# Two-layer encoder: neighbourhood attention, long convolution, gating and product-key experts

A Trainium2 kernel in raw Bass, and a series of changes to it. Each change is traced through the code, then its result is given.

Each of the `DEPTH` = 2 layers streams 328 weight tiles through a `ring` of 4 slots that the SP queue fills. ScalarE splits off the high part of each tile, GpSimd and VectorE subtract it to get the low part, and TensorE forms three products per contraction from the high and low parts. Counting semaphores order the engines: `ring_full`, `hi_ready`, `lo_ready` and `tile_done` carry a tile from load to use, and `Signal.at` gives the threshold for a layer. After the norm, the projections feed attention and the convolution, whose gated sum is projected back before the experts are scored and routed. In the routing halves VectorE builds one-hot operands and weights `experts`, while TensorE alternates routing matmuls with expert tiles and finally accumulates the output in `bank[4]` to `bank[7]`.

## The inputs

The reference program's inputs, by name, type and shape:

~~~text
x: float32 [1, 256, 1024]
norm1_g: float32 [2, 1024]
w_in: float32 [2, 1024, 5120]
gate_b: float32 [2, 2, 1024]
na_q_g: float32 [2, 64]
na_k_g: float32 [2, 64]
na_rpb: float32 [2, 8, 15, 31]
hy_conv_w: float32 [2, 3, 1536]
hy_conv_b: float32 [2, 1536]
hy_w1: float32 [2, 33, 64]
hy_b1: float32 [2, 64]
hy_freq: float32 [2, 64]
hy_w2: float32 [2, 64, 64]
hy_b2: float32 [2, 64]
hy_w3: float32 [2, 64, 1024]
hy_bias: float32 [2, 512]
w_up_na: float32 [2, 512, 1024]
w_up_hy: float32 [2, 512, 1024]
w_out: float32 [2, 1024, 1024]
norm2_g: float32 [2, 1024]
peer_wq: float32 [2, 1024, 2048]
peer_subkeys: float32 [2, 8, 2, 128, 128]
peer_u: float32 [2, 16384, 1024]
peer_v: float32 [2, 16384, 1024]
~~~

## The kernel

This version passes the check below. Parts that the changes do not touch are left out, as marked.

~~~python
import math
from contextlib import ExitStack
import numpy as np
import concourse.bass as bass
from concourse import mybir
from concourse.alu_op_type import AluOpType as ALU
P = 128
D = 1024
S = 256
DEPTH = 2
GRID_W = 64
ROWS = S // GRID_W
NH = 8
HD = 64
KR_MAX = 8
KW = 16
HW = 512
BANDS = 16
POS = 1 + 2 * BANDS
FFN = 64
PH = 8
NK = 128
TOPK = 16
EPS = 1e-6
KT = D // P
TT = S // P
RING = 4
HT = D // 2
T_QK, T_V, T_HY, T_GATE = 0, 8, 12, 24
T_UP, T_OUT, T_WQ, T_U = 40, 48, 56, 72
T_VT = T_U + NK
TILES = T_VT + NK
GROUPS = TILES // RING
AHEAD = 2
ROUTED = 52
HALF = NK // 2
TOK = S // HALF
C_G1, C_G2, C_GB, C_QG, C_KG, C_CW, C_CB = 0, 8, 16, 32, 33, 34, 70
N_COLS = 82
# ... lines 40 to 43 left out
ACT = mybir.ActivationFunctionType
AX = mybir.AxisListType.X
POOL_TILES = T_U + HALF + AHEAD
LOWEST = -3.0e38
MAGIC = 1.5 * 2.0 ** 23
TWO_PI_HI = 6.28125
TWO_PI_LO = 2.0 * math.pi - TWO_PI_HI
PI_BELOW = 3.1415925
class Signal:
    def __init__(self, sem, per_layer):
        self.sem, self.per_layer = sem, per_layer
    def at(self, layer, count):
        return layer * self.per_layer + count
def encoder_kernel(nc, x_in, stream, subkeys, cols, ffn_cols, w1_in, w2_in, w3_in, skip_in, rpb_in,
                   pos_in, dft_in, decay_in, mask_in, mats_in, iota_in, out):
    ctx = ExitStack()
    with ctx:
        def sb(name, shape, dt=F32):
            return ctx.enter_context(nc.sbuf_tensor(name, shape, dt))
        def sem(name):
            return ctx.enter_context(nc.semaphore(name))
        def sig(name, per_layer):
            return Signal(sem(name), per_layer)
# ... lines 67 to 92 left out
        bank = [ctx.enter_context(nc.psum_tensor(f"bank{i}", [P, 512], F32)) for i in range(8)]
# ... lines 94 to 120 left out
        gates = part(61, 16, S)
        h1, h2, arg, turns = part(61, S), part(62, S), part(63, S), part(64, S)
        w3 = part(65, 2, HW)
        w3_sd = part(69, 2, HW)
        w1 = part(73, FFN)
        w2 = part(73.25, FFN)
        ffn_col = part(73.5, 4)
        bias = part(77, NH, TT, S)
        scores = part(93, 2, TT, S)
# ... lines 130 to 177 left out
        ffn_done = sig("ffn_done", 2)
        arg_ready = sig("arg_ready", 2)
        sin_done = sig("sin_done", 2)
        tile_copied = sig("tile_copied", 52)
        v_ready = sig("v_ready", 2)
        ss_done = sig("ss_done", 4)
# ... lines 184 to 228 left out
        def _(sp):
            def load(n, slot):
                sp.dma_start(ring[:, slot, :], stream[bass.ds(n, 1), :, :].rearrange("a p n -> (a p) n")
                             ).then_inc(ring_full[slot].sem, 16)
            def refill(turn, slot):
                for half in range(2):
                    sp.wait_ge(lo_ready[half].sem, turn * RING + (slot + 1 - RING))
                load(turn * RING + slot, slot)
            def layer_loads(l):
                at = bass.ds(l, 1)
                def small(signal, dst, src):
                    sp.dma_start(dst, src).then_inc(signal.sem, 16)
                def offsets(r):
                    qt, p0 = r // 2, (r % 2) * GRID_W
                    small(tables_in, bias[p0:p0 + GRID_W, :, qt, :].rearrange("c h (k n) -> c h k n", k=ROWS),
                          rpb_in[at, :, :, ROWS - 1 - r:2 * ROWS - 1 - r, :].rearrange("a c h k n -> (a c) h k n"))
                sp.wait_ge(trunk_in.sem, trunk_in.at(l, 1))
                small(net_in, w1[0:POS, :], w1_in[at].rearrange("a p n -> (a p) n"))
                small(net_in, pos[0:POS, :], pos_in)
                small(net_in, ffn_col[0:FFN, 0:3], ffn_cols[at].rearrange("a p n -> (a p) n"))
                small(net_in, w2[0:FFN, :], w2_in[at].rearrange("a p n -> (a p) n"))
                small(net_in, w3[0:FFN, :, :], w3_in[at].rearrange("a p b n -> (a p) b n"))
# ... lines 251 to 273 left out
            sp.wait_ge(stored, 16)
        def low_parts(eng, l, i, tile, halves=(0, 1)):
            for half in halves:
                eng.wait_ge(hi_ready.sem, hi_ready.at(l, i * (2 * RING) + (2 * tile + half + 1)))
                part_ = 2 * (tile % AHEAD) + half
                eng.tensor_tensor(w_lo[:, part_, :], ring[:, tile % RING, half * HT:(half + 1) * HT],
                                  w_hi[:, part_, :].bitcast(F32), ALU.subtract).then_inc(lo_ready[half].sem, 1)
        @block.gpsimd
        def _(pool):
            with pool.Fori(0, DEPTH) as l:
                turns_ = POOL_TILES // RING
                with pool.Fori(0, turns_) as i:
                    pool.wait_ge(layer_chain, l + 1)
                    for s in range(RING):
                        low_parts(pool, l, i, s)
                for s in range(POOL_TILES % RING):
                    low_parts(pool, l, 0, turns_ * RING + s)
                with pool.Fori(0, HALF // RING - 1) as i:
                    for s in range(RING):
                        low_parts(pool, l, i, POOL_TILES + s, [1])
                for n in range(POOL_TILES + HALF - RING, T_VT + AHEAD):
                    low_parts(pool, l, 0, n, [1])
                def expert_low(i, n):
                    pool.wait_ge(e_hi_ready.sem, e_hi_ready.at(l, i * RING + (n + 1)))
                    pool.tensor_tensor(e_lo[:, n % AHEAD, :], experts[:, bass.ds(i * RING + n, 1), :].rearrange(
                        "p a t -> p (a t)"), e_hi[:, n % AHEAD, :].bitcast(F32), ALU.subtract
                        ).then_inc(e_lo_ready.sem, 1)
                def v_low(i, n):
                    expert_low(i, n + AHEAD)
                    low_parts(pool, l, i, T_VT + n + AHEAD, [1])
                for n in range(AHEAD):
                    expert_low(0, n)
# ... lines 306 to 308 left out
                for n in range(HALF - RING, HALF):
                    if n == HALF - AHEAD:
                        low_parts(pool, l, 0, T_VT + n + AHEAD, [1])
                        expert_low(0, n + AHEAD)
                    else:
                        v_low(0, n)
                with pool.Fori(0, HALF // RING - 1) as i:
# ... lines 316 to 320 left out
        def _(act):
            steps = [0]
            def high_parts(l, i, tile):
                slot = ring_full[tile % RING]
                act.wait_ge(slot.sem, slot.at(l, i * 16 + 16 * (tile // RING + 1)))
                if tile >= AHEAD:
                    act.wait_ge(tile_done.sem, tile_done.at(l, i * RING + (tile + 1 - AHEAD)))
                for half in range(2):
                    nc.scalar.activation(w_hi[:, 2 * (tile % AHEAD) + half, :],
                                         ring[:, tile % RING, half * HT:(half + 1) * HT], ACT.Copy
                                         ).then_inc(hi_ready.sem, 1)
# ... lines 332 to 335 left out
            with act.Fori(0, DEPTH) as l:
                n_split = [0]
                def split_next():
                    n = n_split[0]
                    n_split[0] += 1
                    high_parts(l, 0, n)
                act.drain()
                act.sem_clear(act_chain)
                def link(ins):
                    steps[0] += 1
                    ins.then_inc(act_chain, 1)
                    act.wait_ge(act_chain, steps[0])
                def root(tmp, src, done):
                    nc.scalar.activation(tmp[:, 0, :], src, ACT.Sqrt, bias=eps_col[:, :]).then_inc(done, 1)
                def load_table(function):
                    nc.scalar.activation(table_dummy[:, :], eps_col[:, :], function)
                def tile_wait(tile):
                    assert n_split[0] == tile + AHEAD
                    split_next()
                def copy_tile(tile, m, dst):
                    tile_wait(tile)
                    nc.scalar.activation(dst, bank[m % 4][:, 0:S], ACT.Copy).then_inc(tile_copied.sem, 1)
                def square(n, b):
                    two = slice(2 * b, 2 * b + 2)
                    nc.scalar.activation(squares[:, two, :], xT[:, two, :], ACT.Square).then_inc(sq_ready.sem, 1)
                def norm_root(n):
                    load_table(ACT.Sqrt)
                    act.wait_ge(ms_done.sem, ms_done.at(l, n))
                    root(norm_tmp, bank[3][:, 0:S], root_ready.sem)
                def norm_high(n):
                    for b in range(KT // 2):
                        act.wait_ge(h_made.sem, h_made.at(l, (n - 1) * (KT // 2) + b + 1))
                        nc.scalar.activation(act_hi[:, 2 * b:2 * b + 2, :], hT[:, 2 * b:2 * b + 2, :], ACT.Copy
                                             ).then_inc(h_hi_ready.sem, 1)
# ... lines 370 to 377 left out
                for m in range(8):
                    tile_wait(T_QK + m)
                    nc.scalar.activation(qk_raw[:, m, :], bank[m % 4][:, 0:S], ACT.Copy)
                    nc.scalar.activation(qk_sq[:, m, :], bank[m % 4][:, 0:S], ACT.Square
                                         ).then_inc(tile_copied.sem, 1)
                def qk_roots(n):
                    act.wait_ge(ss_done.sem, ss_done.at(l, n + 1))
                    if n:
                        act.wait_ge(qk_ready.sem, qk_ready.at(l, n))
                    root(qk_tmp, bank[4 + n % 2][:, :], qk_root.sem)
                def hyena_in(n):
                    copy_tile(T_HY + n, 8 + n, u_pad[:, n, 1:S + 1])
                def sine(n, dst):
                    act.wait_ge(arg_ready.sem, arg_ready.at(l, n))
                    nc.scalar.activation(dst[0:FFN, :], arg[0:FFN, :], ACT.Sin).then_inc(sin_done.sem, 1)
                qk_roots(0)
                tile_wait(T_V)
# ... lines 395 to 413 left out
                def gate(m):
                    tile_wait(T_GATE + m)
                    nc.scalar.activation(gates[:, m, :], bank[m % 4][:, 0:S], ACT.Tanh, scale=0.5,
                                         bias=half_gate_b[:, m:m + 1]).then_inc(tile_copied.sem, 1)
                def head_exp(h):
                    act.wait_ge(scores_ready.sem, scores_ready.at(l, h + 1))
                    for qt in range(TT):
                        last = nc.scalar.activation(probs[:, h % 2, qt, :], scores[:, h % 2, qt, :], ACT.Exp,
                                                    bias=soft[:, h % 2, 0, qt:qt + 1],
                                                    accum_out=soft[:, h % 2, 1, qt:qt + 1])
                        if qt == 0:
                            link(last)
                    last.then_inc(exp_done.sem, 1)
                head_exp(0)
                head_exp(1)
# ... lines 429 to 452 left out
                with act.Fori(0, (T_U - T_WQ) // RING) as w:
                    for s in range(RING):
                        high_parts(l, w, T_WQ + s + AHEAD)
                        nc.scalar.activation(q2T[:, bass.ds(w * RING + s, 1), :].rearrange("p a t -> p (a t)"),
                                             bank[s % 4][:, 0:S], ACT.Copy).then_inc(tile_copied.sem, 1)
                for n in range(8):
                    tt, g = n // 4, n % 4
                    act.wait_ge(score_done.sem, score_done.at(l, n + 1))
                    nc.scalar.activation(s_all[:, tt, g * 512:(g + 1) * 512], bank[4 + g][:, :], ACT.Copy
                                         ).then_inc(score_copied.sem, 1)
                def gelus(first, count):
                    with act.Fori(0, count // RING) as i:
                        for s in range(RING):
                            high_parts(l, i, T_U + first + s + AHEAD)
                            nc.scalar.activation(experts[:, bass.ds(i * RING + (first + s), 1), :].rearrange(
                                "p a t -> p (a t)"), bank[s % 2][:, 0:S], ACT.Gelu_apprx_tanh
                                ).then_inc(gelu_done.sem, 1)
# ... lines 470 to 477 left out
                def expert_high(i, n):
                    nc.scalar.activation(e_hi[:, n % AHEAD, :], experts[:, bass.ds(i * RING + n, 1), :].rearrange(
                        "p a t -> p (a t)"), ACT.Copy).then_inc(e_hi_ready.sem, 1)
# ... lines 481 to 488 left out
                def v_parts(i, n):
                    act.wait_ge(tile_done.sem, tile_done.at(l, i * RING + (T_VT + n + 1)))
                    expert_high(i, n + AHEAD)
                    high_parts(l, i, T_VT + n + AHEAD)
# ... lines 493 to 495 left out
                for n in range(HALF - RING, HALF):
                    if n == HALF - AHEAD:
                        high_parts(l, 0, T_VT + n + AHEAD)
                        act.wait_ge(g_used.sem, g_used.at(l, 2 * HALF))
                        expert_high(0, n + AHEAD)
                    else:
                        v_parts(0, n)
                with act.Fori(0, HALF // RING - 1) as i:
# ... lines 504 to 508 left out
        def _(dve):
            count = [0]
            V = nc.vector
# ... lines 512 to 519 left out
            with dve.Fori(0, DEPTH) as l:
                dve.drain()
                dve.sem_clear(dve_chain)
                def link(ins):
                    count[0] += 1
                    ins.then_inc(dve_chain, 1)
                    dve.wait_ge(dve_chain, count[0])
                def refine(tmp, src):
                    y0, t, y = tmp[:, 1, :], tmp[:, 0, :], tmp[:, 2, :]
                    link(V.reciprocal(y0, tmp[:, 0, :]))
                    link(V.scalar_tensor_tensor(t, y0, -0.5, y0, ALU.mult, ALU.mult))
                    link(V.scalar_tensor_tensor(t, src, EPS, t, ALU.add, ALU.mult))
                    link(V.scalar_tensor_tensor(y, t, 1.5, y0, ALU.add, ALU.mult))
                def norm(n, gain):
                    dve.wait_ge(root_ready.sem, root_ready.at(l, n))
                    refine(norm_tmp, bank[3][:, 0:S])
                    first = (n - 1) * (KT // 2)
                    for b in range(KT // 2 + 1):
                        if b < KT // 2:
                            for k in (2 * b, 2 * b + 1):
                                ins = V.scalar_tensor_tensor(hT[:, k, :], xT[:, k, :], col[:, gain + k:gain + k + 1],
                                                             norm_tmp[:, 2, :], ALU.mult, ALU.mult)
                            ins.then_inc(h_made.sem, 1)
                        if b:
                            dve.wait_ge(h_hi_ready.sem, h_hi_ready.at(l, first + b))
                            two = slice(2 * b - 2, 2 * b)
                            V.tensor_tensor(act_lo[:, two, :], hT[:, two, :], act_hi[:, two, :].bitcast(F32),
                                            ALU.subtract).then_inc(h_ready.sem, 1)
                def two_parts(src, k, n):
                    link(V.tensor_copy(act_hi[:, k:k + n, :], src))
                    return V.tensor_tensor(act_lo[:, k:k + n, :], src, act_hi[:, k:k + n, :].bitcast(F32),
                                           ALU.subtract)
                def sine_argument(n, b):
                    f = slice(0, FFN)
                    dve.wait_ge(ffn_done.sem, ffn_done.at(l, n))
                    link(V.tensor_scalar(arg[f, :], bank[6 - n][f, 0:S], ffn_col[f, b:b + 1], ffn_col[f, 1:2],
                                         ALU.add, ALU.mult))
                    link(V.tensor_scalar(turns[f, :], arg[f, :], 1.0 / (2.0 * math.pi), MAGIC, ALU.mult, ALU.add))
                    link(V.tensor_scalar(turns[f, :], turns[f, :], MAGIC, None, ALU.subtract))
                    link(V.scalar_tensor_tensor(arg[f, :], turns[f, :], -TWO_PI_HI, arg[f, :], ALU.mult, ALU.add))
                    link(V.scalar_tensor_tensor(arg[f, :], turns[f, :], -TWO_PI_LO, arg[f, :], ALU.mult, ALU.add))
                    V.tensor_scalar(arg[f, :], arg[f, :], PI_BELOW, -PI_BELOW, ALU.min, ALU.max
                                    ).then_inc(arg_ready.sem, 1)
                V.tensor_copy(col[:, :], all_cols[:, bass.ds(l, 1), :].rearrange("p a n -> p (a n)"))
                V.tensor_scalar(half_gate_b[:, :], all_cols[:, bass.ds(l, 1), C_GB:C_GB + 16].rearrange(
                    "p a n -> p (a n)"), 0.5, None, ALU.mult)
                V.memset(u_pad[:, :, 0:1], 0.0)
                V.memset(u_pad[:, :, S + 1:S + 2], 0.0).then_inc(setup_done.sem, 1)
                norm(1, C_G1)
                dve.wait_ge(net_in.sem, net_in.at(l, net_in.per_layer))
                f = slice(0, FFN)
                V.tensor_tensor(w3_sd[f, 0, :], w3[f, 0, :], w3[f, 1, :], ALU.add)
                V.tensor_tensor(w3_sd[f, 1, :], w3[f, 0, :], w3[f, 1, :], ALU.subtract
                                ).then_inc(w3_ready.sem, 1)
                def normalise_qk(n):
                    dve.wait_ge(qk_root.sem, qk_root.at(l, n + 1))
                    refine(qk_tmp, bank[4 + n % 2][:, :])
                    gain = C_QG if n < 2 else C_KG
                    V.scalar_tensor_tensor(qk_n[:, 2 * n:2 * n + 2, :].rearrange("p a t -> p (a t)"),
                                           qk_raw[:, 2 * n:2 * n + 2, :].rearrange("p a t -> p (a t)"),
                                           col[:, gain:gain + 1], qk_tmp[:, 2, :], ALU.mult, ALU.mult
                                           ).then_inc(qk_ready.sem, 1)
                sine_argument(1, 0)
                normalise_qk(0)
                dve.wait_ge(sin_done.sem, sin_done.at(l, 1))
                sine_argument(2, 2)
                for n in range(1, 4):
# ... lines 587 to 601 left out
                def conv(n):
                    dve.wait_ge(tile_copied.sem, tile_copied.at(l, 8 + n + 1))
                    w = C_CW + 3 * n
                    link(V.tensor_scalar(u[:, n, :], u_pad[:, n, 1:S + 1], col[:, w + 1:w + 2],
# ... lines 606 to 610 left out
                def head_scores(h):
                    dve.wait_ge(scores_done.sem, scores_done.at(l, h + 1))
                    link(V.scalar_tensor_tensor(scores[:, h % 2, :, :].rearrange("p a t -> p (a t)"),
                                                bank[4 + h % 2][:, :], HD ** -0.5,
                                                bias[:, h, :, :].rearrange("p a t -> p (a t)"),
                                                ALU.mult, ALU.add))
                    V.tensor_reduce(soft[:, h % 2, 0, :], scores[:, h % 2, :, :], AX, ALU.max, negate=True
                                    ).then_inc(scores_ready.sem, 1)
# ... lines 619 to 643 left out
                def times_spectrum(f):
                    re, im = (bank[6], bank[7]) if f == 0 else (bank[4], bank[5])
                    dve.wait_ge(zf_done.sem, zf_done.at(l, f + 1))
                    if f:
# ... lines 648 to 655 left out
                def gated_attention(m):
                    dve.wait_ge(tile_done.sem, tile_done.at(l, T_UP + m // 2 + 1))
                    V.scalar_tensor_tensor(merged[:, m, :], gates[:, m, :], 1.0, bank[m % 4][:, 0:S],
                                           ALU.add, ALU.mult).then_inc(up_used.sem, 1)
                def gated_hyena(m):
                    dve.wait_ge(tile_done.sem, tile_done.at(l, T_UP + 4 + m // 2 + 1))
                    link(V.scalar_tensor_tensor(prod[:, m % 2, 0:S], gates[:, 8 + m, :], 1.0, bank[m % 4][:, 0:S],
                                                ALU.add, ALU.mult))
                    V.tensor_tensor(merged[:, m, :], merged[:, m, :], prod[:, m % 2, 0:S], ALU.add
                                    ).then_inc(up_used.sem, 1)
                def merged_parts(k):
                    dve.wait_ge(up_used.sem, up_used.at(l, 8 + k + 2))
                    two_parts(merged[:, k:k + 2, :], k, 2).then_inc(merged_split.sem, 1)
# ... lines 669 to 701 left out
                    def step(ins):
                        taken[0] += 1
                        ins.then_inc(route_chain, 1)
                        dve.wait_ge(route_chain, taken[0])
# ... lines 706 to 768 left out
                def one_hots(half, i, n):
                    tokens = bass.ds(i * (RING * TOK) + n * TOK, TOK)
                    def over_keys(c, n_keys):
                        return slotT[:, c, tokens].unsqueeze(1).to_broadcast([P, n_keys, TOK])
                    V.tensor_tensor(onehot_j[:, n % 2, :, :], iota_t[:, half * HALF:(half + 1) * HALF, :],
                                    over_keys(1, HALF), ALU.is_equal).then_inc(onehot_chain, 1)
                    V.tensor_tensor(onehot_i[:, n % 2, :, :], iota_t[:, :, :], over_keys(0, NK), ALU.is_equal)
                    built[0] += 1
                    dve.wait_ge(onehot_chain, built[0])
                    V.tensor_tensor(weighted_j[:, n % 2, :, :, :],
                                    onehot_j[:, n % 2, :, :].unsqueeze(1).to_broadcast([P, 3, HALF, TOK]),
                                    slotT[:, 2:5, tokens].unsqueeze(2).to_broadcast([P, 3, HALF, TOK]),
                                    ALU.mult).then_inc(onehot_ready.sem, 1)
                def weight_experts(half, i, n):
                    if n % RING == 0:
                        dve.wait_ge(gelu_done.sem, gelu_done.at(l, (half + 1) * HALF))
                    dve.wait_ge(g_done.sem, g_done.at(l, i * RING + (half * HALF + n + 1)))
                    tokens = bass.ds(i * (RING * TOK) + n * TOK, TOK)
                    w = experts[:, half * HALF:(half + 1) * HALF, tokens]
                    V.tensor_tensor(w, w, bank[2 + n % 2][:, 0:TOK * HALF].rearrange("p (t j) -> p j t", t=TOK),
                                    ALU.mult).then_inc(g_used.sem, 1)
                built = [0]
                dve.drain()
                dve.sem_clear(onehot_chain)
                dve.wait_ge(lo_ready[0].sem, lo_ready[0].at(l, POOL_TILES))
                one_hots(0, 0, 0)
                one_hots(0, 0, 1)
                for half in range(2):
                    with dve.Fori(0, HALF // RING - 1) as i:
                        dve.drain()
                        dve.sem_clear(onehot_chain)
                        built = [0]
                        for s in range(RING):
                            low_parts(V, l, i, POOL_TILES + half * HALF + s, [0])
                            weight_experts(half, i, s)
                            one_hots(half, i, s + 2)
                    dve.drain()
                    dve.sem_clear(onehot_chain)
                    built = [0]
                    for n in range(HALF - RING, HALF):
                        if n < HALF - 1:
                            low_parts(V, l, 0, POOL_TILES + half * HALF + n, [0])
                        weight_experts(half, 0, n)
                        if n == HALF - 1:
                            low_parts(V, l, 0, POOL_TILES + half * HALF + n, [0])
                        if n + 2 < HALF:
                            one_hots(half, 0, n + 2)
                        elif half == 0:
                            one_hots(1, 0, n + 2 - HALF)
                with dve.Fori(0, HALF // RING - 1) as i:
                    for s in range(RING):
                        low_parts(V, l, i, T_VT + HALF + s + AHEAD, [0])
                for n in range(TILES - RING + AHEAD, TILES):
                    low_parts(V, l, 0, n, [0])
                V.drain().then_inc(layer_chain, 1)
                dve.wait_ge(acc_closed.sem, acc_closed.at(l, 1))
                for b in range(4):
                    V.tensor_tensor(xT[:, 2 * b:2 * b + 2, :].rearrange("p a t -> p (a t)"), bank[4 + b][:, :],
                                          xT[:, 2 * b:2 * b + 2, :].rearrange("p a t -> p (a t)"), ALU.add
                                    ).then_inc(trunk_in.sem, 1)
        @block.tensor
        def _(pe):
            T = nc.tensor
            with pe.Fori(0, DEPTH) as l:
                def parts_ready(i, tile, half):
                    pe.wait_ge(lo_ready[half].sem, lo_ready[half].at(l, i * RING + (tile + 1)))
                def weights(part_, tile, k):
                    return part_[:, 2 * (tile % AHEAD) + k // 4, (k % 4) * P:(k % 4 + 1) * P]
                def product(out_, tile, j, k, start, stop):
                    T.matmul(out_, weights(w_hi, tile, j), act_hi[:, k, :], start=start, stop=False,
                             skip_group_check=True)
                    T.matmul(out_, weights(w_hi, tile, j), act_lo[:, k, :], start=False, stop=False,
                             skip_group_check=True)
                    return T.matmul(out_, weights(w_lo, tile, j), act_hi[:, k, :], start=False, stop=stop,
                                    skip_group_check=True)
                def contract(out_, i, tile, wait=None):
                    for k in range(KT):
                        if k % 4 == 0:
                            parts_ready(i, tile, k // 4)
                        if wait is not None:
                            wait(k)
                        ins = product(out_, tile, k, k, k == 0, k == KT - 1)
                    return ins
                def trunk_part(n):
                    def wait(k):
                        if k % 2 == 0:
                            pe.wait_ge(h_ready.sem, h_ready.at(l, (n - 1) * (KT // 2) + k // 2 + 1))
                    return wait
                def project(tile, m, wait=None):
                    if m >= 4:
                        pe.wait_ge(tile_copied.sem, tile_copied.at(l, m - 3))
                    contract(bank[m % 4][:, 0:S], 0, tile, wait=wait).then_inc(tile_done.sem, 1)
                def mean_square(n, b):
                    pe.wait_ge(sq_ready.sem, sq_ready.at(l, (n - 1) * (KT // 2) + b + 1))
                    for k in (2 * b, 2 * b + 1):
                        ins = T.matmul(bank[3][:, 0:S], mean_all, squares[:, k, :], start=(k == 0),
                                       stop=(k == KT - 1), skip_group_check=True)
                    if b == KT // 2 - 1:
                        ins.then_inc(ms_done.sem, 1)
                def qk_mean_square(n):
                    pe.wait_ge(tile_copied.sem, tile_copied.at(l, 2 * n + 2))
                    T.matmul(bank[4 + n % 2][:, :], mean_head, qk_sq[:, 2 * n:2 * n + 2, :].rearrange(
                        "p a t -> p (a t)"), start=True, stop=True).then_inc(ss_done.sem, 1)
                pe.wait_ge(consts_in, 48)
                for b in range(KT // 2):
                    mean_square(1, b)
                for m in range(8):
                    project(T_QK + m, m, trunk_part(1) if m == 0 else None)
                pe.wait_ge(net_in.sem, net_in.at(l, net_in.per_layer))
                qk_mean_square(0)
                T.matmul(bank[5][0:FFN, 0:S], w1[0:POS, :], pos[0:POS, :], start=True, stop=True
                         ).then_inc(ffn_done.sem, 1)
                for n in range(4):
                    for half in range(2):
                        parts_ready(0, T_V + n, half)
                        k, part_ = 2 * n + half, 2 * (n % AHEAD) + half
                        for tt in range(TT):
                            tokens = slice(tt * P, (tt + 1) * P)
                            T.matmul(bank[6 + tt][:, :], act_hi[:, k, tokens], w_hi[:, part_, :],
                                     start=(k == 0), stop=False)
                            T.matmul(bank[6 + tt][:, :], act_hi[:, k, tokens], w_lo[:, part_, :],
                                     start=False, stop=False)
                            ins = T.matmul(bank[6 + tt][:, :], act_lo[:, k, tokens], w_hi[:, part_, :],
                                           start=False, stop=(k == KT - 1))
                    ins.then_inc(tile_done.sem, 1)
                    if n == 2:
                        pe.wait_ge(arg_ready.sem, arg_ready.at(l, 1))
                        pe.wait_ge(sin_done.sem, sin_done.at(l, 1))
                        pe.wait_ge(qk_ready.sem, qk_ready.at(l, 1))
                        qk_mean_square(1)
                        T.matmul(bank[4][0:FFN, 0:S], w2[0:FFN, :], h1[0:FFN, :], start=True, stop=True
                                 ).then_inc(ffn_done.sem, 1)
                project(T_HY, 8)
                pe.wait_ge(arg_ready.sem, arg_ready.at(l, 2))
                qk_mean_square(2)
                project(T_HY + 1, 9)
                pe.wait_ge(qk_ready.sem, qk_ready.at(l, 2))
                qk_mean_square(3)
                for n in range(2, 5):
                    project(T_HY + n, 8 + n)
                pe.wait_ge(sin_done.sem, sin_done.at(l, 2))
                pe.wait_ge(w3_ready.sem, w3_ready.at(l, 1))
                pe.wait_ge(qk_ready.sem, qk_ready.at(l, 4))
                pe.wait_ge(v_ready.sem, v_ready.at(l, 2))
                for n in range(4):
                    sd, tt = n // TT, n % TT
                    T.matmul(bank[4 + n][:, :], h2[0:FFN, tt * P:(tt + 1) * P], w3_sd[0:FFN, sd, :],
                             start=True, stop=True).then_inc(taps_done.sem, 1)
                for n in range(5, 8):
                    project(T_HY + n, 8 + n)
                pe.wait_ge(filters_ready.sem, filters_ready.at(l, 4))
                pe.wait_ge(tables_in.sem, tables_in.at(l, tables_in.per_layer))
                for n in range(4):
                    ri, f = n // TT, n % TT
                    for k in range(TT):
                        ins = T.matmul(bank[4 + n][:, :], dft[:, ri, k, f * P:(f + 1) * P], filters[:, ri, k, :],
                                       start=(k == 0), stop=(k == TT - 1))
                    ins.then_inc(spec_done.sem, 1)
                def head_scores(h):
                    r0, m = (h % 2) * HD, h // 2
                    if h >= 2:
# ... lines 930 to 969 left out
                def up(n, wait=None):
                    for j in (0, 1):
                        m = 2 * n + j
                        if m < 4:
                            pe.wait_ge(tile_copied.sem, tile_copied.at(l, 36))
                        else:
                            pe.wait_ge(up_used.sem, up_used.at(l, m - 3))
                        parts_ready(0, T_UP + n, j)
                        for k in range(4):
                            if wait is not None:
                                wait(k)
                            first = 4 * (n // 4)
                            ins = product(bank[m % 4][:, 0:S], T_UP + n, 4 * j + k, first + k, k == 0, k == 3)
                    ins.then_inc(tile_done.sem, 1)
                pe.wait_ge(attn_split.sem, attn_split.at(l, 1))
                up(0)
                pe.wait_ge(zt_ready.sem, zt_ready.at(l, TT))
                for f in range(TT):
                    for ri in range(2):
                        b = (bank[6], bank[7])[ri] if f == 0 else (bank[4], bank[5])[ri]
                        for k in range(TT):
                            ins = T.matmul(b[:, :], dft[:, ri, k, f * P:(f + 1) * P], z_tok[:, k, :],
# ... lines 992 to 1004 left out
                up(4, lambda k: pe.wait_ge(hyena_ready.sem, hyena_ready.at(l, k + 1)))
                for n in range(5, 8):
                    up(n)
                for k0 in (0, 4):
                    for m in range(2):
                        parts_ready(0, T_OUT + m, k0 // 4)
                        for k in range(k0, k0 + 4):
                            if m == 0 and k % 2 == 0:
                                pe.wait_ge(merged_split.sem, merged_split.at(l, k // 2 + 1))
                            ins = product(bank[4 + m][:, 0:S], T_OUT + m, k, k, k == 0, k == 7)
                        if k0:
                            ins.then_inc(tile_done.sem, 1)
                for m in range(2, 8):
                    if m >= 4:
                        pe.wait_ge(out_used.sem, out_used.at(l, m - 3))
                    contract(bank[4 + m % 4][:, 0:S], 0, T_OUT + m).then_inc(tile_done.sem, 1)
                    if m in (3, 5):
                        mean_square(2, m // 2 - 1)
                mean_square(2, 2)
                mean_square(2, 3)
                for s in range(RING):
                    contract(bank[s % 4][:, 0:S], 0, T_WQ + s, wait=trunk_part(2) if s == 0 else None
                             ).then_inc(tile_done.sem, 1)
                with pe.Fori(1, (T_U - T_WQ) // RING) as w:
                    for s in range(RING):
                        pe.wait_ge(tile_copied.sem, tile_copied.at(l, w * RING + (36 + s - 3)))
                        contract(bank[s % 4][:, 0:S], w, T_WQ + s).then_inc(tile_done.sem, 1)
                pe.wait_ge(tile_copied.sem, tile_copied.at(l, 52))
                pe.wait_ge(subk_in.sem, subk_in.at(l, 16))
                for n in range(8):
                    tt, g = n // 4, n % 4
                    if n >= 4:
                        pe.wait_ge(score_copied.sem, score_copied.at(l, n - 3))
                    for c in range(4):
                        m = 4 * g + c
                        ins = T.matmul(bank[4 + g][:, c * P:(c + 1) * P], q2T[:, m, tt * P:(tt + 1) * P],
                                       subk[:, m, :], start=True, stop=True)
                    ins.then_inc(score_done.sem, 1)
                def u_tile(i, s, first):
                    if first + s >= 2:
                        pe.wait_ge(gelu_done.sem, gelu_done.at(l, i * RING + (first + s - 1)))
                    contract(bank[s % 2][:, 0:S], i, T_U + first + s).then_inc(tile_done.sem, 1)
                def routing_weights(i, s, half):
                    pe.wait_ge(onehot_ready.sem, onehot_ready.at(l, i * RING + (half * HALF + s + 1)))
                    for t in range(TOK):
                        for c in range(3):
                            ins = T.matmul(bank[2 + s % 2][:, t * HALF:(t + 1) * HALF], onehot_i[:, s % 2, :, t],
                                           weighted_j[:, s % 2, c, :, t], start=(c == 0), stop=(c == 2))
                    ins.then_inc(g_done.sem, 1)
                def v_tile(i, s, first):
                    pe.wait_ge(e_lo_ready.sem, e_lo_ready.at(l, i * RING + (first + s + 1)))
                    tile = T_VT + first + s
                    for ct in range(KT):
                        if ct % 4 == 0:
                            parts_ready(i, tile, ct // 4)
                        for w_, e_ in ((w_hi, e_hi), (w_hi, e_lo), (w_lo, e_hi)):
                            ins = T.matmul(bank[4 + ct // 2][:, (ct % 2) * S:(ct % 2 + 1) * S], weights(w_, tile, ct),
                                           e_[:, s % AHEAD, :], start=False, stop=False, skip_group_check=True)
                    ins.then_inc(tile_done.sem, 1)
                for s in range(RING):
                    u_tile(0, s, 0)
                with pe.Fori(0, ROUTED // RING - 1) as i:
                    for s in range(RING):
                        u_tile(i, s, RING)
                pe.wait_ge(slots_ready.sem, slots_ready.at(l, 1))
                for tt in range(TT):
                    for c in range(3):
                        ins = T.transpose(bank[2 + tt][:, c * P:(c + 1) * P], slots[:, tt, c, :], identity)
                    ins.then_inc(slotT_done.sem, 1)
                with pe.Fori(0, (HALF - ROUTED) // RING) as i:
                    for s in range(RING):
                        u_tile(i, s, ROUTED)
                with pe.Fori(0, HALF // RING) as i:
                    for s in range(RING):
                        routing_weights(i, s, 0)
                        u_tile(i, s, HALF)
                for b in range(4):
                    T.matmul(bank[4 + b][:, :], zeros[:, 0:P], zeros[:, :], start=True, stop=False,
                             skip_group_check=True)
                with pe.Fori(0, HALF // RING) as i:
                    for s in range(RING):
                        routing_weights(i, s, 1)
                        v_tile(i, s, 0)
                with pe.Fori(0, HALF // RING) as i:
                    for s in range(RING):
                        v_tile(i, s, HALF)
                for b in range(4):
                    ins = T.matmul(bank[4 + b][:, :], zeros[:, 0:P], zeros[:, :], start=False, stop=True,
                                   skip_group_check=True)
                ins.then_inc(acc_closed.sem, 1)
def constants():
# ... lines 1096 to 1110 left out
    mask = np.tile(np.where(inside, 0.0, -1e30).astype(f32), (2, ROWS))
    head = np.kron(np.eye(P // HD), np.full((HD, HD), 1.0 / HD))
    mats = np.stack([np.eye(P), np.full((P, P), 1.0 / D), head], axis=1).astype(f32)
    iota = np.tile(np.arange(P, dtype=f32), (P, 1))
# ... lines 1115 to 1119 left out
def by_tiles(w):
    k, m = w.shape
    return w.reshape(k // P, P, m // P, P).transpose(2, 1, 0, 3).reshape(m // P, P, k)
def layer_stream(l, w_in, w_up_na, w_up_hy, w_out, peer_wq, peer_u, peer_v):
    na, hy = NH * HD, HW
    v = w_in[l][:, 2 * na:3 * na].reshape(4, 2, P, na).transpose(0, 2, 1, 3).reshape(4, P, D)
    up = [by_tiles(w[l]).reshape(4, 2, P, HW).transpose(0, 2, 1, 3).reshape(4, P, D) for w in (w_up_na, w_up_hy)]
    ut = peer_u[l].reshape(NK, NK, KT, P).transpose(1, 3, 2, 0).reshape(NK, P, D)
    vt = peer_v[l].reshape(NK, NK, D).transpose(1, 0, 2)
    return [by_tiles(w_in[l][:, 0:2 * na]), v, by_tiles(w_in[l][:, 3 * na:3 * na + 3 * hy]),
            by_tiles(w_in[l][:, 3 * na + 3 * hy:]), *up, by_tiles(w_out[l]), by_tiles(peer_wq[l]),
            ut, vt]
def kernel(**inputs):
# ... lines 1133 to 1139 left out
    def column(v):
        return v.reshape(DEPTH, -1, P).transpose(0, 2, 1)
    gate_b = a["gate_b"].reshape(DEPTH, 2 * D)
    taps = a["hy_conv_w"].reshape(DEPTH, 3, 12, P).transpose(0, 3, 2, 1).reshape(DEPTH, P, 36)
    cols = np.concatenate([
        column(a["norm1_g"]), column(a["norm2_g"]), column(gate_b),
        np.tile(a["na_q_g"], (1, 2))[:, :, None], np.tile(a["na_k_g"], (1, 2))[:, :, None],
# ... lines 1147 to 1160 left out
    arrays = {k: np.ascontiguousarray(v) for k, v in arrays.items()}
    nc = bacc.Bacc("TRN2", target_bir_lowering=False, num_devices=1)
    aps = {k: nc.dram_tensor(k, v.shape, mybir.dt.from_np(v.dtype), kind="ExternalInput").ap()
           for k, v in arrays.items()}
    out = nc.dram_tensor("out", (P, KT, S), F32, kind="ExternalOutput").ap()
# ... lines 1166 to 1170 left out
~~~

## The check

Each version is built for the chip and then run in the instruction-level simulator with its race detector on. The run must end, and the outputs must be finite and agree with the reference within bounds. A version can fail by a data race (a PSUM bank conflict among them), a semaphore race, a deadlock, NaN or inf, wrong values, a read of memory that it has not written, or a refusal by the build. The simulator fills memory that was never written with NaN and refuses most reads of bytes that still belong to an earlier tile.

## Change 1, to the kernel above

~~~diff
--- before.py
+++ after.py
@@ -552,7 +552,7 @@
                 def sine_argument(n, b):
                     f = slice(0, FFN)
                     dve.wait_ge(ffn_done.sem, ffn_done.at(l, n))
-                    link(V.tensor_scalar(arg[f, :], bank[6 - n][f, 0:S], ffn_col[f, b:b + 1], ffn_col[f, 1:2],
+                    link(V.tensor_scalar(arg[f, :], bank[5][f, 0:S], ffn_col[f, b:b + 1], ffn_col[f, 1:2],
                                          ALU.add, ALU.mult))
                     link(V.tensor_scalar(turns[f, :], arg[f, :], 1.0 / (2.0 * math.pi), MAGIC, ALU.mult, ALU.add))
                     link(V.tensor_scalar(turns[f, :], turns[f, :], MAGIC, None, ALU.subtract))
~~~

`sine_argument` now reads its pre-activation from `bank[5]` on both calls, where it read `bank[6 - n]`. Two things are to be checked: whether `bank[5][f, 0:S]` holds the `w2` product when `sine_argument(2, 2)` reads it, and whether the writes of `qk_mean_square(1)` and `qk_mean_square(3)` to `bank[5]` are ordered against that read.

TensorE writes the `w1` product to `bank[5]` and the `w2` product to `bank[4][0:FFN, 0:S]`, raising `ffn_done` to 1 and 2. Between them it issues `qk_mean_square(1)`, whose target `bank[4 + n % 2][:, :]` is bank 5, all 128 partitions and 512 columns, with `start=True, stop=True`. That overwrites the `w1` product. At `ffn_done` 2, `bank[5][f, 0:S]` holds `mean_head` applied to `qk_sq[:, 2, :]`, the mean square of a query head, while the `w2` product lies in bank 4.

On ordering, the TensorE page of the Trainium skill states that MATMULs complete in program order, so `ffn_done` 2 also proves `qk_mean_square(1)` complete. `qk_mean_square(3)` stands after `pe.wait_ge(arg_ready.sem, arg_ready.at(l, 2))`, which the last operation of `sine_argument(2, 2)` raises. The read is ordered against both writes, so what it takes is a finite, settled and unrelated quantity.

The sine of that quantity, once biased, scaled and range-reduced, is the second hidden layer. TensorE multiplies `h2` by `w3_sd` into the filter taps, so the convolution branch and the output carry wrong numbers.

Verdict: it gives wrong values.

Result: the version gave wrong values.

~~~text
output 0 (1, 256, 1024): relative error 9.315e-01 (under 2e-2 is asked for); farthest at (0, 75, 679): -15.635461807250977 for 26.68319320678711
~~~

## Change 2, to the kernel above

~~~diff
--- before.py
+++ after.py
@@ -799,22 +799,19 @@
                         dve.sem_clear(onehot_chain)
                         built = [0]
                         for s in range(RING):
-                            low_parts(V, l, i, POOL_TILES + half * HALF + s, [0])
                             weight_experts(half, i, s)
                             one_hots(half, i, s + 2)
+                            low_parts(V, l, i, POOL_TILES + half * HALF + s, [0])
                     dve.drain()
                     dve.sem_clear(onehot_chain)
                     built = [0]
                     for n in range(HALF - RING, HALF):
-                        if n < HALF - 1:
-                            low_parts(V, l, 0, POOL_TILES + half * HALF + n, [0])
                         weight_experts(half, 0, n)
-                        if n == HALF - 1:
-                            low_parts(V, l, 0, POOL_TILES + half * HALF + n, [0])
                         if n + 2 < HALF:
                             one_hots(half, 0, n + 2)
                         elif half == 0:
                             one_hots(1, 0, n + 2 - HALF)
+                        low_parts(V, l, 0, POOL_TILES + half * HALF + n, [0])
                 with dve.Fori(0, HALF // RING - 1) as i:
                     for s in range(RING):
                         low_parts(V, l, i, T_VT + HALF + s + AHEAD, [0])
~~~

In both routing halves, VectorE's `low_parts` call moves after `weight_experts` and `one_hots`, and the special case for the last step goes. Two things are to be checked: whether no `g_done` or `gelu_done` wait in `weight_experts` depends on a `lo_ready[0]` increment now issued later, and whether the closing `low_parts` calls get their `hi_ready` counts without a cycle through `g_used`.

VectorE starts with `lo_ready[0]` at `POOL_TILES`, 138. Step k of the first half handles tile 138 + k. Its `g_done` wait needs `routing_weights` k, which TensorE issues after the `u_tile` of tile 135 + k. That tile needs count 136 + k, and steps before k have given 138 + k. In the second half tile 199 + k comes first, needing 200 + k against 202 + k given. The one-hots of step k were built two steps earlier. `gelu_done` at 64 needs tile 135, and at 128 tile 199, count 200 with 202 given. The delayed increment feeds neither wait.

The closing steps of the second half handle tiles 262 to 265. ScalarE issues `high_parts` for tile 264 at `n` = 62, then waits for `g_used` at `2 * HALF`, 128, and splits tile 265 at `n` = 63. That split of tile 264 needs its load, for which SP waits on the low parts of tile 260, and tile 262 done, whose low half came at step 60. At step 63 `weight_experts` makes the 128th `g_used` increment before `low_parts` waits for tile 265. Its `g_done` of 128 follows tile 262, so no circle closes.

Verdict: it passes the check.

Result: the version passed the check.

## Change 3, on top of change 2

~~~diff
--- before.py
+++ after.py
@@ -871,8 +871,8 @@
                     mean_square(1, b)
                 for m in range(8):
                     project(T_QK + m, m, trunk_part(1) if m == 0 else None)
+                qk_mean_square(0)
                 pe.wait_ge(net_in.sem, net_in.at(l, net_in.per_layer))
-                qk_mean_square(0)
                 T.matmul(bank[5][0:FFN, 0:S], w1[0:POS, :], pos[0:POS, :], start=True, stop=True
                          ).then_inc(ffn_done.sem, 1)
                 for n in range(4):
@@ -888,11 +888,12 @@
                             ins = T.matmul(bank[6 + tt][:, :], act_lo[:, k, tokens], w_hi[:, part_, :],
                                            start=False, stop=(k == KT - 1))
                     ins.then_inc(tile_done.sem, 1)
+                    if n == 1:
+                        pe.wait_ge(arg_ready.sem, arg_ready.at(l, 1))
+                        qk_mean_square(1)
                     if n == 2:
-                        pe.wait_ge(arg_ready.sem, arg_ready.at(l, 1))
                         pe.wait_ge(sin_done.sem, sin_done.at(l, 1))
                         pe.wait_ge(qk_ready.sem, qk_ready.at(l, 1))
-                        qk_mean_square(1)
                         T.matmul(bank[4][0:FFN, 0:S], w2[0:FFN, :], h1[0:FFN, :], start=True, stop=True
                                  ).then_inc(ffn_done.sem, 1)
                 project(T_HY, 8)
~~~

`qk_mean_square(0)` moves ahead of the `net_in` wait, and `qk_mean_square(1)` with its `arg_ready` wait moves from after the third V tile to after the second. Two things are to be checked: whether `sine_argument(1, 0)` has finished reading `bank[5]` before `qk_mean_square(1)` overwrites it, and whether `bank[4]` is free and `qk_sq` written when `qk_mean_square(0)` runs without `net_in`.

`sine_argument(1, 0)` reads `bank[5]` in its first `tensor_scalar`. `link` makes VectorE wait for that operation to complete, four more linked operations follow, and the final clamp raises `arg_ready` to 1. TensorE runs `pe.wait_ge(arg_ready.sem, arg_ready.at(l, 1))` directly before `qk_mean_square(1)`, so the read is over. The count needs `ffn_done` 1, from the `w1` matmul issued before the V loop. The open groups in `bank[6]` and `bank[7]` are safe, because `start=True` clears bits only in its own 2 KiB bank.

`qk_mean_square(0)` writes `bank[4]`. Earlier in the layer TensorE writes `bank[m % 4]` and `bank[3]`. The previous layer's residual add read bank 4, and `dve.drain()` at the head of VectorE's layer loop ends that read before `norm(1, C_G1)` raises the `h_ready` counts that `trunk_part(1)` needs. `qk_sq` carries its `tile_copied` increment on the Square; the count asked for is 2, and `project` at `m` = 7 had already waited for 4. The operands are `mean_head`, used after `pe.wait_ge(consts_in, 48)`, and `qk_sq`. The `net_in` wait still precedes the matmul on `w1`.

Verdict: it passes the check.

Result: the version passed the check.

## Change 4, to the kernel above

~~~diff
--- before.py
+++ after.py
@@ -891,11 +891,12 @@
                             ins = T.matmul(bank[6 + tt][:, :], act_lo[:, k, tokens], w_hi[:, part_, :],
                                            start=False, stop=(k == KT - 1))
                     ins.then_inc(tile_done.sem, 1)
+                    if n == 1:
+                        pe.wait_ge(arg_ready.sem, arg_ready.at(l, 1))
+                        qk_mean_square(1)
                     if n == 2:
-                        pe.wait_ge(arg_ready.sem, arg_ready.at(l, 1))
                         pe.wait_ge(sin_done.sem, sin_done.at(l, 1))
                         pe.wait_ge(qk_ready.sem, qk_ready.at(l, 1))
-                        qk_mean_square(1)
                         T.matmul(bank[4][0:FFN, 0:S], w2[0:FFN, :], h1[0:FFN, :], start=True, stop=True
                                  ).then_inc(ffn_done.sem, 1)
                 project(T_HY, 8)
~~~

The `arg_ready` wait and `qk_mean_square(1)` move from after the third V tile to after the second. Two things are to be checked: whether `arg_ready` can reach its first count without work that TensorE issues after that wait, and whether the `sin_done` and `qk_ready` waits left at `n == 2` order the `w2` matmul after the write of `h1` and the reads of `bank[4]`.

VectorE reaches `sine_argument(1, 0)` after `norm(1, C_G1)`, its `net_in` wait and the two `w3_sd` operations. The `h_ready` increments of that norm were consumed by `trunk_part(1)` in the first projection, and TensorE passed its own `net_in` wait before the V loop. The remaining wait is `ffn_done` 1, raised by the `w1` matmul, which stands before V tile 0. So `arg_ready` 1 needs nothing that TensorE issues after the second V tile. The wait inside `qk_mean_square(1)` asks for `tile_copied` 4, which `project` already required at `m` = 7. The linked first operation has ended its read of `bank[5]`.

At `n == 2` the `w2` matmul reads `h1` and writes `bank[4]`. `sine` attaches its `sin_done` increment to the ACTIVATE that writes `dst[0:FFN, :]`. `bank[4]` is read by ScalarE's `root` and by the third operation of `refine`. `normalise_qk(0)` waits for `qk_root` 1, links every `refine` operation and only then raises `qk_ready` to 1. Both waits still stand directly before the matmul, so its operand is written and its bank is free.

Verdict: it passes the check.

Result: the version passed the check.
